# A change to a kernel

A Trainium2 kernel in raw Bass. Each change is traced through the code before it is run; then its result is given, and at the end why.

## The inputs

From the reference program:

~~~python
D_MODEL = 2048
BATCH = 1
SEQ = 512
DEPTH = 1
P_DIM = 256
CHUNK = 64
MIX_WIDTH = D_MODEL
MLSTM_WIDTH = MIX_WIDTH // 2
MLSTM_HEADS = 8
MLSTM_HEAD_DIM = MLSTM_WIDTH // MLSTM_HEADS
QK_CONV = 4
POOL_WIDTH = MIX_WIDTH - MLSTM_WIDTH
POOL_WINDOWS = (2, 4, 8, 16)
POOL_GROUPS = len(POOL_WINDOWS)
POOL_GROUP_WIDTH = POOL_WIDTH // POOL_GROUPS
D_FF = 4 * D_MODEL
IN_COLS = 4 * MLSTM_WIDTH + 2 * MLSTM_HEADS + POOL_WIDTH
SPLITS = [MLSTM_WIDTH, 2 * MLSTM_WIDTH, 3 * MLSTM_WIDTH, 4 * MLSTM_WIDTH,
          4 * MLSTM_WIDTH + MLSTM_HEADS, 4 * MLSTM_WIDTH + 2 * MLSTM_HEADS]
EPS = 1e-6
kernel_name = "hybrid_mlstm_pool_stream_block"
_drawn_inputs = setup_inputs
def setup_inputs(seed: int = 0) -> dict:
    key = jax.random.key(seed)
    ks = jax.random.split(key, 24)
    H = MLSTM_HEADS
    nrm = lambda k, shape, s: jax.random.normal(k, shape, jnp.float32) * s
    gain = lambda k, shape: 1.0 + 0.05 * jax.random.normal(k, shape, jnp.float32)
    f_bias = jnp.linspace(3.0, 6.0, H, dtype=jnp.float32)
    b_gates = jnp.concatenate([
        nrm(ks[3], (DEPTH, H), 0.1),
        f_bias[None, :] + nrm(ks[4], (DEPTH, H), 0.1)], axis=-1)
    return {
        "x": nrm(ks[0], (BATCH, SEQ, D_MODEL), 1.0),
        "p": nrm(ks[1], (DEPTH, BATCH, SEQ, P_DIM), 1.0),
        "w_in": nrm(ks[2], (DEPTH, D_MODEL, IN_COLS), D_MODEL ** -0.5),
        "b_gates": b_gates,
        "w_qk_conv": nrm(ks[5], (DEPTH, QK_CONV, 2 * MLSTM_WIDTH), QK_CONV ** -0.5),
        "g_mlstm": gain(ks[6], (DEPTH, MLSTM_WIDTH)),
        "w_pool": nrm(ks[7], (DEPTH, POOL_GROUPS, POOL_GROUP_WIDTH, POOL_GROUP_WIDTH), POOL_GROUP_WIDTH ** -0.5),
        "pool_scale": gain(ks[8], (DEPTH, POOL_WIDTH)),
        "w_out": nrm(ks[9], (DEPTH, MIX_WIDTH, D_MODEL), MIX_WIDTH ** -0.5),
        "g_mix_pre": gain(ks[10], (DEPTH, D_MODEL)),
        "g_mix_post": gain(ks[11], (DEPTH, D_MODEL)),
        "w_ff1": nrm(ks[12], (DEPTH, D_MODEL, D_FF), D_MODEL ** -0.5),
        "w_ff2": nrm(ks[13], (DEPTH, D_FF, D_MODEL), D_FF ** -0.5),
        "g_ff_pre": gain(ks[14], (DEPTH, D_MODEL)),
        "g_ff_post": gain(ks[15], (DEPTH, D_MODEL)),
        "w_ple_proj": nrm(ks[16], (DEPTH, P_DIM, D_MODEL), P_DIM ** -0.5),
        "w_ple_gate": nrm(ks[17], (DEPTH, D_MODEL, D_MODEL), D_MODEL ** -0.5),
        "g_ple_gate": gain(ks[18], (DEPTH, D_MODEL)),
        "g_ple_post": gain(ks[19], (DEPTH, D_MODEL)),
    }
def setup_inputs(seed=0):
    import zlib
    import numpy as np
    out = dict(_drawn_inputs(seed))
    spreads = {}
    factors = {'g_mlstm': 3.085, 'g_ple_gate': 5.804}
    for name, (base, spread) in spreads.items():
        noise = np.random.default_rng([zlib.crc32(name.encode()), seed]).standard_normal(out[name].shape)
        drawn = base * np.exp(spread * noise) if base else spread * noise
        out[name] = __import__('jax').numpy.asarray(drawn.astype(out[name].dtype))
    for name, factor in factors.items():
        out[name] = (out[name] * factor).astype(out[name].dtype)
    return out
~~~

## The kernel

This version passes the check below. Parts that the changes do not touch are left out, as marked.

~~~python
from contextlib import ExitStack
import concourse.bass as bass
from concourse import mybir
F32 = mybir.dt.float32
F32R = mybir.dt.float32r
ALU = mybir.AluOpType
ACT = mybir.ActivationFunctionType
P = 128
S = 512
D = 2048
KT = D // P
H = 8
HH = H // 2
TT = S // P
NT = 4
CONV = 4
# ... lines 17 to 19 left out
CHUNKS = 8
HT = FF // CHUNKS // P
DEPTH = 4
LEAD = DEPTH - 1
U_V0 = 0
U_GATES = U_V0 + 8
U_O0 = U_GATES + 1
# ... lines 27 to 39 left out
U_FF = U_OUT1 + 24
FF_UNITS = 32
U_P = U_FF + CHUNKS * FF_UNITS
U_PLE = U_P + 1
U_GATE = U_PLE + 4
UNITS = U_GATE + 32
(G_V0, G_O0, G_Q0, G_K0, G_O1, G_V1, G_Q1, G_K1, G_U0, G_U1, G_POOL0, G_POOL1, G_OUT) = range(13)
G_FF = G_OUT + 4
G_PLE = G_FF + 6 * CHUNKS
G_GATE = G_PLE + 4
C_MIX_PRE, C_MIX_POST, C_FF_PRE, C_FF_POST, C_PLE_GATE, C_PLE_POST = (KT * i for i in range(6))
C_MLSTM = 6 * KT
C_POOL = C_MLSTM + H
C_CONV = C_POOL + 8
C_BIAS = C_CONV + 16 * CONV
PARAMS = C_BIAS + 2
OFF = [(0, 1), (0, 2), (0, 3), (1, 2), (1, 3), (2, 3)]
BLOCK = {(j, j): j for j in range(TT)} | {jt: TT + i for i, jt in enumerate(OFF)}
BLOCKS = len(BLOCK)
NEG = -1e30
# ... lines 60 to 71 stand in the diff
def build(nc, stream, x_t, params, out_t):
    ctx = ExitStack()
    with ctx:
        def sem(name):
            return ctx.enter_context(nc.semaphore(name))
        def sb(name, shape, dt=F32, stack=ctx):
            return stack.enter_context(nc.sbuf_tensor(name, shape, dt))
        hb = sb("hb", [P, KT, S])
        xh = sb("xh", [P, KT, S], F32R)
        xl = sb("xl", [P, KT, S], F32R)
        raw = sb("raw", [P, DEPTH, 1024])
        wh = sb("wh", [P, DEPTH, 1024], F32R)
        wl = sb("wl", [P, DEPTH, 1024], F32R)
        tmp = sb("tmp", [P, 2, S])
        row = sb("row", [P, S])
        ssq = sb("ssq", [P, S])
        ident = sb("ident", [P, P])
        ones = sb("ones", [P, P])
        mask = sb("mask", [P, P])
        par = sb("par", [P, PARAMS])
# ... lines 92 to 98 stand in the diff
        den = sb("den", [P, TT])
        cssq = sb("cssq", [P, TT])
        crs = sb("crs", [P, TT])
        mixer = ExitStack()
        with mixer:
            vh = sb("vh", [P, TT, HH, 130], F32R, mixer)
# ... lines 105 to 109 left out
            dw = sb("dw", [P, BLOCKS * P], F32, mixer)
            ph = sb("ph", [P, BLOCKS * P], F32R, mixer)
            pl = sb("pl", [P, BLOCKS * P], F32R, mixer)
        acc = sb("acc", [P, KT, S])
# ... lines 114 to 117 left out
        emb = sb("emb", [P, KT, S])
        ssq2 = sb("ssq2", [P, S])
        ml = ssq[0:H, :]
        cn = tmp[:, 0, :]
        bank = [ctx.enter_context(nc.psum_tensor(f"bank{i}", [P, 512], F32)) for i in range(8)]
# ... lines 123 to 126 left out
        hi_ready = sem("hi_ready")
        lo_ready = sem("lo_ready")
        pieces = sem("pieces")
        tile_read = sem("tile_read")
# ... lines 131 to 133 left out
        sq_ready = sem("sq_ready")
        ss_ready = sem("ss_ready")
# ... lines 136 to 139 left out
        g_sb = sem("g_sb")
        g_tr = sem("g_tr")
        g_ln = sem("g_ln")
        g_x = sem("g_x")
# ... lines 144 to 164 left out
        cn_ready = sem("cn_ready")
        tr_mm = sem("tr_mm")
        cell_ready = sem("cell_ready")
        pool_f = sem("pool_f")
# ... lines 169 to 174 stand in the diff
        p_copied = sem("p_copied")
        ffrow = sem("ffrow")
        ffrow_v = sem("ffrow_v")
        gsig = sem("gsig")
# ... lines 179 to 187 left out
        def linker(eng, chain):
            count = [0]
            def link(*instructions):
                for ins in instructions:
                    ins.then_inc(chain, 1)
                count[0] += len(instructions)
                eng.wait_ge(chain, count[0])
# ... lines 195 to 198 left out
        def _(sp):
            def load(u, first=False):
                sp.dma_start(raw[:, u % DEPTH, :], stream[u]).then_inc(raw_in[u % DEPTH], 16)
            xv = x_t.rearrange("(j k p) t -> j p k t", k=2, p=P)
            for j in range(KT // 2):
# ... lines 204 to 206 left out
                if j == 0:
                    sp.dma_start(par[:, :], params).then_inc(par_in, 16)
            def load_loop(lo, hi):
                with sp.Fori(lo, hi) as i:
                    for s in range(DEPTH):
                        sp.wait_ge(lo_ready, DEPTH * i + (s + 1 - DEPTH))
                        src = stream[bass.ds(DEPTH * i + s, 1)].rearrange("o p n -> p (o n)")
                        sp.dma_start(raw[:, s, :], src).then_inc(raw_in[s], 16)
# ... lines 215 to 218 left out
            for j in range(KT // 2):
                sp.dma_start(hb[:, 2 * j:2 * j + 2, :], xv[j]).then_inc(xr_in, 16)
            load_loop(turn, UNITS // DEPTH)
            ov = out_t.rearrange("(k p) t -> k p t", p=P)
            for m in VECTOR_TILES:
                sp.wait_ge(out_v, VECTOR_TILES.index(m) + 1)
                sp.dma_start(ov[m], hb[:, m, :]).then_inc(stored, 16)
            sp.wait_ge(stored, 16 * KT)
        @block.gpsimd
        def _(pool):
            pool.memset(ones[:, :], 1.0).then_inc(consts, 1)
            pool.memset(eps[:, :], EPS).then_inc(consts, 1)
            pool.memset(ident[:, :], 1.0).then_inc(pool_chain, 1)
            pool.memset(mask[:, :], 0.0).then_inc(pool_chain, 1)
            pool.wait_ge(pool_chain, 2)
            pool.affine_select(out=ident[:, :], in_=ident[:, :], compare_op=ALU.is_equal, fill=0.0,
# ... lines 235 to 245 stand in the diff
                pool.tensor_tensor(acc[:, m, :], acc[:, m, :], row[:, :], ALU.mult).then_inc(pool_chain, 1)
                pool.wait_ge(pool_chain, 3 + i)
                pool.tensor_tensor(hb[:, m, :], hb[:, m, :], acc[:, m, :], ALU.add).then_inc(out_g, 1)
        @block.tensor
        def _(pe):
            held = {}
            def claim(g_, n):
                b = banks_of(g_) + n
                if b in held:
                    pe.wait_ge(tile_read, held[b] + 1)
                held[b] = NT * g_ + n
                return bank[b]
            def three(out, a, b, first, last):
                pe.matmul(out, a[0], b[0], start=first, stop=False)
                pe.matmul(out, a[0], b[1], start=False, stop=False)
                return pe.matmul(out, a[1], b[0], start=False, stop=last)
# ... lines 262 to 272 stand in the diff
                        st, en = first and k == 0, last and k == 1
                        if tokens_out:
                            x = tuple(v[:, n * P:(n + 1) * P] for v in x)
                            mm = three(out[:, :], x, weights(u, k, 0, S), st, en)
                        else:
                            mm = three(out[:, :], weights(u, k, n * P, (n + 1) * P), x, st, en)
                    mm.then_inc(pieces, inc if n == 0 else 1)
            X = (xh, xl)
# ... lines 281 to 285 left out
            def stat(b, src, held_until=None):
                pe.matmul(bank[b][:, :], ones[:, :], src[:, :], start=True, stop=True).then_inc(stat_mm, 1)
            pe.wait_ge(consts, 4)
            for j in range(7):
                unit(U_V0 + j, G_V0, X, (2 * j, 2 * j + 1), (xl_ready, 0), j == 0, False, True)
            pe.wait_ge(ss_ready, KT)
            for t in range(TT):
                pe.matmul(bank[5][:, 2 * t:2 * t + 2], ssq[:, t * P:(t + 1) * P], ones[:, 0:2],
                          start=True, stop=True)
            stat(4, ssq)
# ... lines 296 to 316 stand in the diff
                    tr = pe.transpose(bank[6][:, H * i:H * (i + 1)], column_source(i), ident[0:H, 0:H])
                tr.then_inc(c_tr, 1)
            def column_source(i):
                if i < TT:
                    return tmp[0:H, 0, i * P:(i + 1) * P]
                if i < BLOCKS:
                    o = pair_at(i - TT)
# ... lines 324 to 332 stand in the diff
            group(U_K0, G_K0)
            def R(h):
                pe.wait_ge(sel_ready, h + 1)
                if h:
                    pe.wait_ge(d_ready, h)
                pe.matmul(bank[4][:, :], nsel[:, h % 2, :], ml, start=True, stop=True).then_inc(r_mm, 1)
            def scores(h):
# ... lines 340 to 347 left out
                for j in range(TT):
                    k = (kh[:, hl, j * P:(j + 1) * P], kl[:, hl, j * P:(j + 1) * P])
                    q = (qh[:, hl, j * P:(j + 1) * P], ql[:, hl, j * P:(j + 1) * P])
                    mm = three(bank[5][:, j * P:(j + 1) * P], k, q, True, True)
                mm.then_inc(s_mm, 1)
                for j, b, c in ((0, 6, 0), (1, 7, 0), (2, 7, 2 * P)):
# ... lines 354 to 356 left out
                    mm = three(bank[b][:, c:c + n], k, q, True, True)
# ... lines 358 to 388 left out
            def pool_unit(u, g_, src, need):
                pe.wait_ge(lo_ready, u + 1)
                pe.wait_ge(pool_l, need)
                s = u % DEPTH
                for n in range(NT):
                    out = claim(g_, n)
                    for k in range(2):
                        c = 512 * (n // 2) + 256 * k + P * (n % 2)
                        kt = 2 * (n // 2) + k
                        mm = three(out[:, :], (wh[:, s, c:c + P], wl[:, s, c:c + P]),
                                   (src[0][:, kt, :], src[1][:, kt, :]), k == 0, k == 1)
                    mm.then_inc(pieces, 1)
            pe.wait_ge(cell_ready, H)
            pool_unit(U_POOL0, G_POOL0, (qh, ql), NT)
            need = (xl_ready, XL_MIX)
            pooled = (tile_read, NT * G_POOL0 - H)
            for j in range(4):
                unit(U_OUT0A + j, G_OUT, X, (2 * j, 2 * j + 1), need, j == 0, False)
            pool_unit(U_POOL1, G_POOL1, (kh, kl), 2 * NT)
            for j in range(4):
                unit(U_OUT0B + j, G_OUT, X, (8 + 2 * j, 9 + 2 * j), pooled, False, j == 3)
# ... lines 410 to 416 stand in the diff
                for k in range(2 + NT):
                    for j in range(8 if k < 2 else 4):
                        l = 8 * k + j if k < 2 else 16 + 4 * (k - 2) + j
                        s = (U_FF + l) % DEPTH
                        last = j == (7 if k < 2 else 3)
                        pe.wait_ge(lo_ready, FF_UNITS * c + (U_FF + l + 1))
                        if k < 2:
                            src, need_ = X, (xl_ready, XL_FF + 2 * j + 2)
                        else:
                            src, need_ = (hidh, hidl), (hid_l, HT * c + (2 * j + 2))
                        pe.wait_ge(*need_)
                        b = banks_of(G_FF + k)
                        for n in range(NT):
                            if j == 0:
                                pe.wait_ge(tile_read, NT * 6 * c + (NT * (G_FF + k - 2) + n + 1))
                            for kk in range(2):
                                kt = 2 * j + kk
                                o = S * kk + n * P
                                mm = three(bank[b + n][:, :], (wh[:, s, o:o + P], wl[:, s, o:o + P]),
                                           (src[0][:, kt, :], src[1][:, kt, :]),
                                           j == 0 and kk == 0, last and kk == 1)
                            mm.then_inc(pieces, 1)
# ... lines 439 to 465 stand in the diff
            link = linker(act, act_chain)
            def split(u):
                act.wait_ge(raw_in[u % DEPTH], 16 * (u // DEPTH + 1))
                if u >= DEPTH:
                    act.wait_ge(pieces, 4 * (u - DEPTH + 1))
# ... lines 471 to 495 stand in the diff
                link(inverse_rms(row[:, :], bank[4][:, :]))
                inverse_rms(tokf[:, :], bank[5][:, 0:2 * TT:2]).then_inc(row_ready, 1)
            def v_high(u):
                act.wait_ge(row_ready, 1)
                if u > U_V0 + 7:
                    act.wait_ge(n_mm, HH)
                for t in range(TT):
                    done(u, t)
                    act.activation(vh[:, t, :, 0:P], bank[t][:, :].rearrange("p (h d) -> p h d", h=HH),
                                   ACT.Copy, scale=tokf[:, t:t + 1]).then_inc(vh_ready, 1)
            def forget_ln():
                act.wait_ge(g_x, 1)
                link(act.activation(dw[0:H, 0:S], tmp[0:H, 1, :], ACT.Abs))
                link(act.activation(dw[0:H, 0:S], dw[0:H, 0:S], ACT.Exp, scale=-1.0))
                act.activation(dw[0:H, 0:S], dw[0:H, 0:S], ACT.Ln, bias=1.0).then_inc(g_ln, 1)
            def floor_exp():
                act.wait_ge(c_ready, 1)
                act.activation(colt[:, BLOCKS:, :], colt[:, BLOCKS:, :], ACT.Exp).then_inc(em_ready, 1)
            def sigmoid_o(b):
                for n in range(NT):
                    act.wait_ge(tile_read, NT * (G_O1 if b else G_O0) + n + 1)
                    act.activation(hb[:, HH * b + n, :], hb[:, HH * b + n, :], ACT.Sigmoid).then_inc(sig_ready, 1)
            def silu(i):
                dst = (qh, kh)[(i // NT) % 2]
# ... lines 520 to 525 left out
            def exps(h):
                act.wait_ge(diag_ready, h + 1)
                for j in range(TT):
                    act.activation(dw[:, j * P:(j + 1) * P], dw[:, j * P:(j + 1) * P], ACT.Exp,
                                   bias=colt[:, j, h:h + 1])
                for i, (j, t) in enumerate(OFF):
                    o = (TT + i) * P
                    e = act.activation(dw[:, o:o + P], bank[4][:, t * P:(t + 1) * P], ACT.Exp,
                                       bias=colt[:, TT + i, h:h + 1])
                e.then_inc(d_ready, 1)
            def p_high(h):
                for i, (a, b) in enumerate(P_PARTS):
# ... lines 538 to 540 left out
                    act.activation(ph[:, a:b], dw[:, a:b], ACT.Copy).then_inc(p_h, 1)
# ... lines 542 to 544 left out
            def pool_high(i):
                dst = (qh, kh)[i // NT]
                act.wait_ge(pool_f, i + 1)
                act.activation(dst[:, i % NT, :], tmp[:, i % 2, :], ACT.Copy).then_inc(pool_h, 1)
            def cell_high(kt):
                act.wait_ge(cell_ready, kt + 1)
                act.activation(xh[:, kt, :], hb[:, kt, :], ACT.Copy).then_inc(xh_ready, 1)
            def pooled_high(b, u):
                for n in range(NT):
                    done(u, n)
                    act.activation(xh[:, 8 + NT * b + n, :], bank[4 + n][:, :], ACT.Copy,
                                   scale=g(C_POOL, NT * b + n)).then_inc(xh_ready, 1)
# ... lines 557 to 563 stand in the diff
            def row_stat(n_stat, dst, b):
                act.wait_ge(stat_mm, n_stat)
                return inverse_rms(dst, bank[b][:, :])
            during = {u: [] for u in range(UNITS)}
            before = {u: [] for u in range(UNITS)}
            def at(u, f, *args, first=False):
# ... lines 570 to 593 left out
            before[U_POOL0].insert(0, lambda: act.wait_ge(pieces, 4 * U_POOL0))
# ... lines 595 to 607 left out
            row_stat(2, row[:, :], 3).then_inc(row_ready, 1)
            def hidden(c, j):
                t = HT * c + j
                act.wait_ge(tile_read, 6 * NT * c + (NT * G_FF + j + 1))
                r = tmp[:, j % 2, :]
# ... lines 613 to 664 stand in the diff
                    sigmoid_gate(i, n)
                    if n:
                        final_square(NT * i + n - 1)
                final_square(NT * i + NT - 1)
            for u in range(U_GATE, UNITS):
                j = u - U_GATE
                if j < 8:
                    post_high(3, 2 * j, C_PLE_GATE)
# ... lines 673 to 684 stand in the diff
            for i, m in enumerate(POOL_TILES):
                act.wait_ge(out_g, i + 1)
                act.dma_start(ov[m], hb[:, m, :]).then_inc(stored, 16)
        @block.vector
        def _(dve):
# ... lines 690 to 705 stand in the diff
                 *[dve.memset(win[:, t:t + 1], 1.0 / (t + 1)) for t in range(16)])
            dve.wait_ge(par_in, 16)
            for j in range(8):
                dve.wait_ge(x_in[j], 16)
                for kt in (2 * j, 2 * j + 1):
                    dve.wait_ge(xh_ready, kt + 1)
                    dve.scalar_tensor_tensor(out=xl[:, kt, :], in0=hb[:, kt, :], scalar=g(C_MIX_PRE, kt),
# ... lines 713 to 719 stand in the diff
                    shape = bank[t][:, :].rearrange("p (h d) -> p h d", h=HH)
                    dve.scalar_tensor_tensor(out=vl[:, t, :, 0:P], in0=shape, scalar=tokf[:, t:t + 1],
                                             in1=vh[:, t, :, 0:P].bitcast(F32), op0=ALU.mult,
                                             op1=ALU.subtract).then_inc(tile_read, 1)
            def scaled(u, at_tile):
                for n in range(NT):
                    done(u, n)
                    dve.tensor_tensor(hb[:, at_tile + n, :], bank[n][:, :], row[:, :],
# ... lines 728 to 742 stand in the diff
            bb = dw[0:H, S:2 * S]
            for t in range(TT):
                o = slice(t * P, (t + 1) * P)
                e = dve.tensor_tensor_scan(bb[:, o], ones[0:H, :], fg[:, o], 0.0, ALU.mult, ALU.add)
                link(e)
# ... lines 748 to 757 left out
            for i, (j, t) in enumerate(OFF):
                o, e = pair_at(i), t * P
                src = gi[:, j * P:(j + 1) * P] if t == j + 1 else dw[0:H, pair_at(i - 1):pair_at(i - 1) + P]
# ... lines 761 to 891 left out
            def pool_low(i):
                dst, hi = ((ql, qh), (kl, kh))[i // NT]
# ... lines 894 to 902 left out
            dve.wait_ge(tile_read, NT * (G_U0 + 1))
# ... lines 904 to 906 left out
            for kt in range(H):
                dve.wait_ge(xh_ready, KT + kt + 1)
                dve.tensor_tensor(xl[:, kt, :], hb[:, kt, :], xh[:, kt, :].bitcast(F32),
                                  ALU.subtract).then_inc(xl_ready, 1)
            def pooled_low(b):
                for n in range(NT):
                    kt = 8 + NT * b + n
                    dve.wait_ge(xh_ready, KT + kt + 1)
                    dve.scalar_tensor_tensor(out=xl[:, kt, :], in0=bank[4 + n][:, :],
                                             scalar=g(C_POOL, NT * b + n), in1=xh[:, kt, :].bitcast(F32),
                                             op0=ALU.mult, op1=ALU.subtract).then_inc(tile_read, 1)
            pooled_low(0)
            dve.wait_ge(tile_read, NT * (G_POOL0 + 1))
            pool_half(1)
            pooled_low(1)
            for i in range(NT):
                u = U_OUT0B + 3 + 8 * i
                for n in range(NT):
                    done(u, n)
# ... lines 926 to 960 stand in the diff
                        if k < 2:
                            j = NT * k + n
                            if j >= 2:
                                dve.wait_ge(hid_l, HT * c + (j - 1))
                            dve.tensor_scalar(tmp[:, j % 2, :], b[:, :], 0.0, None, ALU.max)\
                               .then_inc(tile_read, 1)
                            if j:
                                low(j - 1)
                            if j == HT - 1:
                                low(j)
                        else:
# ... lines 972 to 1003 stand in the diff
                    dve.wait_ge(gsig, m + 1)
                    dve.tensor_tensor(acc[:, m, :], acc[:, m, :], emb[:, m, :], ALU.mult)\
                       .then_inc(prod_ready, 1)
                for n in range(NT + 2):
                    m = NT * i + n
                    if n < NT:
                        done(U_GATE + 8 * i + 7, n)
                        dve.tensor_tensor(acc[:, m, :], bank[banks_of(G_GATE + i) + n][:, :], row[:, :],
                                          ALU.mult).then_inc(tile_read, 1)
# ... lines 1013 to 1023 stand in the diff
P_PARTS = [(0, S), (S, S + 3 * P), (S + 3 * P, S + 6 * P)]
VECTOR_TILES = [m for m in range(KT) if m % 3 != 1]
POOL_TILES = [m for m in range(KT) if m % 3 == 1]
# ... lines 1027 to 1059 left out
    par = np.zeros((P, PARAMS), np.float32)
# ... lines 1061 to 1074 left out
~~~

## The check

Each version is built for the chip and then run in the instruction-level simulator with its race detector on. The run must end, and the outputs must be finite and agree with the reference within bounds. A version can fail by a data race, a semaphore race, a deadlock, NaN or inf, wrong values, a read of memory that it has not written, or a refusal by the build. The simulator fills memory that was never written with NaN and refuses most reads of bytes that still belong to an earlier tile.

## Change 1, to the kernel above

~~~diff
--- before.py
+++ after.py
@@ -60,12 +60,15 @@
 XL_MIX = KT
 XL_FF = XL_MIX + H
 XL_GATE = XL_FF + KT
+SQ_X, SQ_MIX, SQ_H, SQ_FF, SQ_G, SQ_END = ((0, 0), (16, 16), (32, 32), (47, 48), (63, 64), (78, 80))
 EXP_MAX = 88.0
 def banks_of(g):
     if g in (G_POOL0, G_POOL1):
         return 4
-    if g < G_OUT or G_PLE <= g < G_GATE:
+    if g < G_OUT:
         return 0
+    if G_PLE <= g < G_GATE:
+        return 4 if g == G_PLE + 2 else 0
     if g >= G_GATE:
         return 4 * ((g - G_GATE + 1) % 2)
     return 4 * ((g - G_OUT) % 2)
@@ -92,7 +95,6 @@
         eps = sb("eps", [P, 1])
         win = sb("win", [P, 16])
         tokf = sb("tokf", [P, TT])
-        gsb = sb("gsb", [P, TT, 2 * H])
         colt = sb("colt", [P, BLOCKS + TT, H])
         mp = sb("mp", [H, TT])
         nsel = sb("nsel", [H, 2, P])
@@ -169,6 +171,7 @@
         pool_h = sem("pool_h")
         pool_l = sem("pool_l")
         h_ready = sem("h_ready")
+        scaled_acc = sem("scaled_acc")
         hid_h = sem("hid_h")
         hid_l = sem("hid_l")
         ff_sq = sem("ff_sq")
@@ -235,11 +238,31 @@
                                base=0, pattern=[[-1, P]], channel_multiplier=1).then_inc(consts, 1)
             pool.affine_select(out=mask[:, :], in_=mask[:, :], compare_op=ALU.is_ge, fill=NEG,
                                base=0, pattern=[[1, P]], channel_multiplier=-1).then_inc(consts, 1)
-            with pool.Fori(0, UNITS // DEPTH) as i:
-                for s in range(DEPTH):
-                    pool.wait_ge(hi_ready, DEPTH * i + s + 1)
-                    pool.tensor_tensor(wl[:, s, :], raw[:, s, :], wh[:, s, :].bitcast(F32),
-                                       ALU.subtract).then_inc(lo_ready, 1)
+            def low(i, s):
+                pool.wait_ge(hi_ready, DEPTH * i + (s + 1))
+                pool.tensor_tensor(wl[:, s, :], raw[:, s, :], wh[:, s, :].bitcast(F32),
+                                   ALU.subtract).then_inc(lo_ready, 1)
+            def low_loop(lo, hi):
+                with pool.Fori(lo, hi) as i:
+                    for s in range(DEPTH):
+                        low(i, s)
+            def low_and_sum(lo, hi, first, base):
+                for u in range(DEPTH * lo, DEPTH * hi):
+                    low(u // DEPTH, u % DEPTH)
+                    if 0 <= u - first < 8:
+                        for kt in (2 * (u - first), 2 * (u - first) + 1):
+                            if kt:
+                                pool.wait_ge(sq_ready, base[0] + kt)
+                                pool.wait_ge(ss_ready, base[1] + kt)
+                                pool.tensor_tensor(ssq[:, :], ssq[:, :], tmp[:, kt % 2, :],
+                                                   ALU.add).then_inc(ss_ready, 1)
+            ff_lo, ff_hi = (U_FF + LEAD) // DEPTH, (U_FF + LEAD + 7) // DEPTH + 1
+            g_lo, g_hi = (U_GATE + LEAD) // DEPTH, (U_GATE + LEAD + 7) // DEPTH + 1
+            low_loop(0, ff_lo)
+            low_and_sum(ff_lo, ff_hi, U_FF + LEAD, SQ_H)
+            low_loop(ff_hi, g_lo)
+            low_and_sum(g_lo, g_hi, U_GATE + LEAD, SQ_G)
+            low_loop(g_hi, UNITS // DEPTH)
             pool.wait_ge(row_ready, 4)
             for i, m in enumerate(POOL_TILES):
                 pool.wait_ge(fin_g, m + 1)
@@ -262,11 +285,14 @@
             def weights(u, k, c0, c1):
                 s = u % DEPTH
                 return (wh[:, s, S * k + c0:S * k + c1], wl[:, s, S * k + c0:S * k + c1])
-            def unit(u, g_, rhs, kts, need=None, first=True, last=True, tokens_out=False, inc=1):
+            def unit(u, g_, rhs, kts, need=None, first=True, last=True, tokens_out=False, inc=1,
+                     busy=None):
                 pe.wait_ge(lo_ready, u + 1)
                 if need:
                     pe.wait_ge(need[0], need[1] + kts[1] + 1)
                 for n in range(NT):
+                    if busy and n == busy[0]:
+                        pe.wait_ge(busy[1], 1)
                     out = claim(g_, n) if first else bank[banks_of(g_) + n]
                     for k, kt in enumerate(kts):
                         x = (rhs[0][:, kt, :], rhs[1][:, kt, :])
@@ -296,21 +322,16 @@
             unit(U_V0 + 7, G_V0, X, (14, 15), (xl_ready, 0), False, True, True)
             pe.wait_ge(lo_ready, U_GATES + 1)
             s = U_GATES % DEPTH
-            for t in range(TT):
-                for kt in range(KT):
-                    a = (xh[:, kt, t * P:(t + 1) * P], xl[:, kt, t * P:(t + 1) * P])
-                    w = (wh[:, s, 2 * H * kt:2 * H * (kt + 1)], wl[:, s, 2 * H * kt:2 * H * (kt + 1)])
-                    mm = three(bank[6][:, 2 * H * t:2 * H * (t + 1)], a, w, kt == 0, kt == KT - 1)
-                if t < TT - 1:
-                    mm.then_inc(pieces, 1)
+            for kt in range(KT):
+                o = 2 * H * kt
+                mm = three(bank[6][:, :], (wh[:, s, o:o + P], wl[:, s, o:o + P]),
+                           (xh[:, kt, :], xl[:, kt, :]), kt == 0, kt == KT - 1)
             mm.then_inc(g_mm, 1)
-            def gates_across():
+            def forget_down():
                 pe.wait_ge(g_sb, 1)
                 pe.wait_ge(row_ready, 1)
-                for b, c in ((7, 0), (5, H)):
-                    for t in range(TT):
-                        tr = pe.transpose(bank[b][0:H, t * P:(t + 1) * P], gsb[:, t, c:c + H], ident[:, :])
-                tr.then_inc(g_tr, 1)
+                pe.matmul(bank[5][0:H, :], ident[0:2 * H, H:2 * H], dw[0:2 * H, 0:S],
+                          start=True, stop=True).then_inc(g_tr, 1)
             def columns_across():
                 pe.wait_ge(c_sb, 1)
                 for i in range(BLOCKS + TT):
@@ -324,9 +345,9 @@
                     return dw[0:H, o:o + P]
                 return tmp[0:H, 1, (i - BLOCKS) * P:(i - BLOCKS + 1) * P]
             for j in range(8):
-                unit(U_O0 + j, G_O0, X, (2 * j, 2 * j + 1), None, j == 0, j == 7, inc=2 if j == 0 else 1)
+                unit(U_O0 + j, G_O0, X, (2 * j, 2 * j + 1), None, j == 0, j == 7, inc=5 if j == 0 else 1)
                 if j == 1:
-                    gates_across()
+                    forget_down()
                 if j == 5:
                     columns_across()
             group(U_Q0, G_Q0)
@@ -410,7 +431,7 @@
             for i in range(3):
                 group(U_OUT1 + 8 * i, G_OUT + 1 + i)
             pe.wait_ge(tile_read, NT * (G_OUT + 3))
-            pe.wait_ge(ss_ready, 2 * KT)
+            pe.wait_ge(ss_ready, SQ_MIX[1] + KT)
             stat(3, ssq)
             pe.wait_ge(row_ready, 2)
             with pe.Fori(0, CHUNKS) as c:
@@ -439,27 +460,30 @@
             for i in range(2):
                 for n in range(NT):
                     held[banks_of(G_PLE - 2 + i) + n] = NT * (G_PLE - 2 + i) + n
-            for n in range(2):
-                pe.wait_ge(tile_read, NT * (G_PLE - 1) + n + 1)
-            pe.wait_ge(ss_ready, 3 * KT)
-            stat(4, ssq)
+            pe.wait_ge(tile_read, NT * (G_PLE - 1) + 3)
+            pe.wait_ge(ss_ready, SQ_H[1] + KT)
+            stat(6, ssq)
             pe.wait_ge(p_copied, 2)
             for i in range(4):
+                if i == 2:
+                    pe.wait_ge(ss_ready, SQ_FF[1] + KT)
+                    pe.wait_ge(tile_read, NT * G_PLE)
+                    stat(7, ssq2)
+                    pe.wait_ge(ffrow, 1)
                 if i == 3:
-                    pe.wait_ge(ss_ready, 4 * KT)
-                    stat(5, ssq2)
-                unit(U_PLE + i, G_PLE + i, X, (KT - 2, KT - 1), None, True, True, inc=5 if i == 0 else 1)
+                    pe.wait_ge(ffrow_v, 1)
+                unit(U_PLE + i, G_PLE + i, X, (KT - 2, KT - 1), None, True, True, inc=5 if i == 0 else 1,
+                     busy=(3, ffrow_v) if i == 2 else None)
             need = (xl_ready, XL_GATE)
-            pe.wait_ge(ffrow, 3)
             group(U_GATE, G_GATE, need)
             pe.wait_ge(tile_read, NT * G_GATE)
-            pe.wait_ge(ss_ready, 5 * KT)
+            pe.wait_ge(ss_ready, SQ_G[1] + KT)
             stat(3, ssq)
             pe.wait_ge(row_ready, 3)
             for i in range(3):
                 group(U_GATE + 8 * (i + 1), G_GATE + 1 + i)
             pe.wait_ge(tile_read, NT * (G_GATE + 3))
-            pe.wait_ge(ss_ready, 6 * KT)
+            pe.wait_ge(ss_ready, SQ_END[1] + KT)
             stat(4, ssq2)
         @block.scalar
         def _(act):
@@ -471,25 +495,31 @@
                 act.activation(wh[:, u % DEPTH, :], raw[:, u % DEPTH, :], ACT.Copy).then_inc(hi_ready, 1)
             def done(u, n):
                 act.wait_ge(pieces, 4 * u + n + 1)
-            sq = [0]
-            def square(src, bar=None):
-                i = sq[0]
-                if i >= 2:
-                    act.wait_ge(ss_ready, i - 1)
-                act.activation(tmp[:, i % 2, :], src, ACT.Square).then_inc(sq_ready, 1)
-                sq[0] += 1
+            def square(src, base, kt):
+                if kt >= 2:
+                    act.wait_ge(ss_ready, base[1] + kt - 1)
+                act.activation(tmp[:, kt % 2, :], src, ACT.Square).then_inc(sq_ready, 1)
+            def square_h(base, kt):
+                if kt == 0:
+                    act.activation(ssq[:, :], hb[:, 0, :], ACT.Square).then_inc(ss_ready, 1)
+                else:
+                    if kt >= 3:
+                        act.wait_ge(ss_ready, base[1] + kt - 1)
+                    act.activation(tmp[:, kt % 2, :], hb[:, kt, :], ACT.Square).then_inc(sq_ready, 1)
             def inverse_rms(dst, src, n=1.0 / D):
                 link(act.activation(dst, src, ACT.Ln, scale=n, bias=eps[:, :]))
                 return act.activation(dst, dst, ACT.Exp, scale=-0.5)
             act.wait_ge(par_in, 16)
+            split(0)
             for j in range(8):
                 act.wait_ge(x_in[j], 16)
                 for kt in (2 * j, 2 * j + 1):
                     act.activation(xh[:, kt, :], hb[:, kt, :], ACT.Copy,
                                    scale=g(C_MIX_PRE, kt)).then_inc(xh_ready, 1)
-                split(j)
+                if j:
+                    split(j)
                 for kt in (2 * j, 2 * j + 1):
-                    square(hb[:, kt, :])
+                    square(hb[:, kt, :], SQ_X, kt)
             def stat_x():
                 act.wait_ge(consts, 4)
                 act.wait_ge(stat_mm, 1)
@@ -557,7 +587,7 @@
             def mix_squares(i):
                 for n in range(NT):
                     act.wait_ge(tile_read, NT * (G_OUT + i) + n + 1)
-                    square(acc[:, NT * i + n, :])
+                    square(acc[:, NT * i + n, :], SQ_MIX, NT * i + n)
             def post_high(stage, kt, col):
                 act.wait_ge(h_ready, KT * (stage - 2) + kt + 1)
                 act.activation(xh[:, kt, :], hb[:, kt, :], ACT.Copy, scale=g(col, kt)).then_inc(xh_ready, 1)
@@ -613,52 +643,63 @@
                 act.activation(r, r, ACT.Square).then_inc(ff_sq, 1)
                 act.wait_ge(ff_sq, t + 1)
                 act.activation(hidh[:, j, :], r, ACT.Copy).then_inc(hid_h, 1)
-            for l in range(FF_UNITS):
-                if l < 8:
-                    post_high(2, 2 * l, C_FF_PRE)
-                    post_high(2, 2 * l + 1, C_FF_PRE)
-                split(U_FF + l + LEAD)
-                if l == 8:
-                    for kt in range(KT):
-                        square(hb[:, kt, :])
-                if l in (8, 16):
-                    for n in range(NT):
-                        j = NT * (l // 8 - 1) + n
-                        hidden(0, j)
-            with act.Fori(1, CHUNKS) as c:
+            def chunk(c, during):
                 for l in range(FF_UNITS):
                     u = U_FF + l + LEAD
+                    if l < 8:
+                        during(l)
                     act.wait_ge(raw_in[u % DEPTH], 16 * FF_UNITS // DEPTH * c + 16 * (u // DEPTH + 1))
                     act.wait_ge(pieces, 4 * FF_UNITS * c + 4 * (u - DEPTH + 1))
                     act.activation(wh[:, u % DEPTH, :], raw[:, u % DEPTH, :], ACT.Copy).then_inc(hi_ready, 1)
                     if l in (8, 16):
                         for n in range(NT):
-                            j = NT * (l // 8 - 1) + n
-                            hidden(c, j)
+                            hidden(c, NT * (l // 8 - 1) + n)
+                    if l < 8:
+                        during(l + 0.5)
+                    elif l > 16:
+                        during(l)
+            def first_chunk(l):
+                k = int(l)
+                for kt in (2 * k, 2 * k + 1):
+                    if k >= 8:
+                        return
+                    if l == k:
+                        post_high(2, kt, C_FF_PRE)
+                    else:
+                        square_h(SQ_H, kt)
+            def ff_squares(i):
+                for n in range(NT):
+                    act.wait_ge(tile_read, NT * (G_PLE - NT + i) + n + 1)
+                    square(acc[:, NT * i + n, :], SQ_FF, NT * i + n)
+            def last_chunk(l):
+                if l in (20, 24, 28):
+                    ff_squares(int(l) // 4 - 5)
+            chunk(0, first_chunk)
+            with act.Fori(1, CHUNKS - 1) as c:
+                chunk(c, lambda l: None)
+            chunk(CHUNKS - 1, last_chunk)
+            ff_squares(NT - 1)
+            split(U_P + LEAD)
             act.wait_ge(stat_mm, 3)
-            act.activation(row[:, :], bank[4][:, :], ACT.Ln, scale=1.0 / D, bias=eps[:, :]).then_inc(ffrow, 1)
-            split(U_P + LEAD)
-            act.wait_ge(tile_read, NT * G_PLE)
-            for u in range(U_PLE, U_GATE):
-                if u < U_PLE + 2:
-                    for m in range(8 * (u - U_PLE), 8 * (u - U_PLE) + 8):
-                        square(acc[:, m, :])
-                split(u + LEAD)
-                if u == U_PLE + 3:
-                    act.wait_ge(ss_ready, 4 * KT)
-                    act.activation(tmp[:, 0, :], row[:, :], ACT.Exp, scale=-2.0).then_inc(ffrow, 1)
-                    act.wait_ge(ffrow_v, 1)
-                    link(act.activation(tmp[:, 1, :], tmp[:, 0, :], ACT.Ln, bias=eps[:, :]))
-                    act.activation(tmp[:, 0, :], tmp[:, 1, :], ACT.Copy, scale=0.5).then_inc(ffrow, 1)
-                    act.wait_ge(ffrow_v, 2)
-                    act.activation(row[:, :], tmp[:, 0, :], ACT.Exp, scale=-1.0).then_inc(ffrow, 1)
+            act.activation(row[:, :], bank[6][:, :], ACT.Ln, scale=1.0 / D, bias=eps[:, :]).then_inc(ffrow, 1)
+            act.wait_ge(ffrow, 1)
+            act.wait_ge(ss_ready, SQ_FF[1] + KT)
+            act.activation(tmp[:, 0, :], row[:, :], ACT.Exp, scale=-2.0).then_inc(ffrow, 1)
+            split(U_PLE + LEAD)
+            split(U_PLE + 1 + LEAD)
+            act.wait_ge(ffrow_v, 1)
+            act.activation(tmp[:, 1, :], tmp[:, 0, :], ACT.Ln, bias=eps[:, :]).then_inc(ffrow, 1)
+            act.wait_ge(ffrow_v, 2)
+            act.activation(row[:, :], tmp[:, 0, :], ACT.Exp, scale=-1.0).then_inc(ffrow, 1)
+            split(U_PLE + 2 + LEAD)
+            split(U_PLE + 3 + LEAD)
             def sigmoid_gate(i, n):
                 m = NT * i + n
                 act.wait_ge(tile_read, NT * (G_GATE + i) + n + 1)
                 act.activation(acc[:, m, :], acc[:, m, :], ACT.Sigmoid).then_inc(gsig, 1)
             def final_square(m):
                 act.wait_ge(prod_ready, m + 1)
-                square(acc[:, m, :])
+                square(acc[:, m, :], SQ_END, m)
                 act.activation(acc[:, m, :], acc[:, m, :], ACT.Copy, scale=g(C_PLE_POST, m)).then_inc(fin_g, 1)
             def gate_group(i):
                 for n in range(NT):
@@ -673,12 +714,13 @@
                     post_high(3, 2 * j + 1, C_PLE_GATE)
                 if u + LEAD < UNITS:
                     split(u + LEAD)
+                if j < 8:
+                    square_h(SQ_G, 2 * j)
+                    square_h(SQ_G, 2 * j + 1)
                 if j == 8:
-                    for kt in range(KT):
-                        square(hb[:, kt, :])
                     row_stat(5, row[:, :], 3).then_inc(row_ready, 1)
-                if j in (10, 17, 25):
-                    gate_group((j - 9) // 8 if j != 10 else 0)
+                if j in (9, 17, 25):
+                    gate_group((j - 9) // 8)
             gate_group(3)
             row_stat(6, row[:, :], 4).then_inc(row_ready, 1)
             ov = out_t.rearrange("(k p) t -> k p t", p=P)
@@ -690,16 +732,13 @@
             link = linker(dve, dve_chain)
             def done(u, n):
                 dve.wait_ge(pieces, 4 * u + n + 1)
-            ss = [0]
-            def add_square(dst):
-                i = ss[0]
-                dve.wait_ge(sq_ready, i + 1)
-                if i % KT == 0:
-                    dve.tensor_copy(dst[:, :], tmp[:, i % 2, :]).then_inc(ss_ready, 1)
+            def add_square(dst, base, kt):
+                dve.wait_ge(sq_ready, base[0] + kt + 1)
+                if kt == 0:
+                    dve.tensor_copy(dst[:, :], tmp[:, 0, :]).then_inc(ss_ready, 1)
                 else:
-                    dve.wait_ge(ss_ready, i)
-                    dve.tensor_tensor(dst[:, :], dst[:, :], tmp[:, i % 2, :], ALU.add).then_inc(ss_ready, 1)
-                ss[0] += 1
+                    dve.wait_ge(ss_ready, base[1] + kt)
+                    dve.tensor_tensor(dst[:, :], dst[:, :], tmp[:, kt % 2, :], ALU.add).then_inc(ss_ready, 1)
             link(*[dve.memset(vh[:, t, :, P:P + 1].bitcast(F32), 1.0) for t in range(TT)],
                  *[dve.memset(vh[:, t, :, P + 1:P + 2].bitcast(F32), 0.0) for t in range(TT)],
                  *[dve.memset(vl[:, t, :, P:P + 2].bitcast(F32), 0.0) for t in range(TT)],
@@ -713,7 +752,7 @@
                                              in1=xh[:, kt, :].bitcast(F32), op0=ALU.mult,
                                              op1=ALU.subtract).then_inc(xl_ready, 1)
                 for kt in (2 * j, 2 * j + 1):
-                    add_square(ssq)
+                    add_square(ssq, SQ_X, kt)
             def v_low(b, u):
                 for t in range(TT):
                     dve.wait_ge(vh_ready, NT * b + t + 1)
@@ -728,15 +767,14 @@
                                       ALU.mult).then_inc(tile_read, 1)
             v_low(0, U_V0 + 7)
             dve.wait_ge(g_mm, 1)
-            for t in range(TT):
-                e = dve.tensor_scalar(gsb[:, t, :], bank[6][:, 2 * H * t:2 * H * (t + 1)],
-                                      tokf[:, t:t + 1], None, ALU.mult)
-            e.then_inc(g_sb, 1)
+            dve.tensor_tensor(dw[0:2 * H, 0:S], bank[6][0:2 * H, :], row[0:2 * H, :], ALU.mult).then_inc(g_sb, 1)
+            gi, fg = tmp[0:H, 0, :], tmp[0:H, 1, :]
+            dve.wait_ge(g_sb, 1)
+            link(dve.tensor_scalar(gi, dw[0:H, 0:S], par[0:H, C_BIAS:C_BIAS + 1], None, ALU.add))
             dve.wait_ge(g_tr, 1)
-            gi, fg = tmp[0:H, 0, :], tmp[0:H, 1, :]
             dve.tensor_scalar(fg, bank[5][0:H, :], par[0:H, C_BIAS + 1:C_BIAS + 2], None,
                               ALU.add).then_inc(g_x, 1)
-            link(dve.tensor_scalar(gi, bank[7][0:H, :], par[0:H, C_BIAS:C_BIAS + 1], None, ALU.add))
+            dve.wait_ge(g_x, 1)
             dve.wait_ge(g_ln, 1)
             link(dve.scalar_tensor_tensor(out=fg, in0=fg, scalar=0.0, in1=dw[0:H, 0:S],
                                           op0=ALU.min, op1=ALU.subtract))
@@ -926,35 +964,42 @@
                     dve.tensor_copy(acc[:, NT * i + n, :], bank[banks_of(G_OUT + i) + n][:, :])\
                        .then_inc(tile_read, 1)
                     if n:
-                        add_square(ssq)
-                add_square(ssq)
-            def post_norm(stage, post, pre):
+                        add_square(ssq, SQ_MIX, NT * i + n - 1)
+                add_square(ssq, SQ_MIX, NT * i + NT - 1)
+            def post_norm(stage, post, pre, between=None):
                 def low(kt):
                     dve.wait_ge(xh_ready, KT * stage + kt + 1)
                     dve.scalar_tensor_tensor(out=xl[:, kt, :], in0=hb[:, kt, :], scalar=g(pre, kt),
                                              in1=xh[:, kt, :].bitcast(F32), op0=ALU.mult,
                                              op1=ALU.subtract).then_inc(xl_ready, 1)
+                def scale(kt):
+                    dve.tensor_tensor(acc[:, kt, :], acc[:, kt, :], row[:, :], ALU.mult).then_inc(scaled_acc, 1)
+                scale(0)
                 for kt in range(KT):
-                    link(dve.tensor_tensor(acc[:, kt, :], acc[:, kt, :], row[:, :], ALU.mult))
+                    if between:
+                        between(kt)
+                    if kt >= 2 or kt == 1:
+                        low(kt - 1)
+                    dve.wait_ge(scaled_acc, KT * (stage - 2) + kt + 1)
                     dve.scalar_tensor_tensor(out=hb[:, kt, :], in0=acc[:, kt, :], scalar=g(post, kt),
                                              in1=hb[:, kt, :], op0=ALU.mult, op1=ALU.add).then_inc(h_ready, 1)
-                    if kt:
-                        low(kt - 1)
+                    if kt + 1 < KT:
+                        scale(kt + 1)
                 low(KT - 1)
             dve.wait_ge(row_ready, 2)
             dve.wait_ge(xr_in, 16 * KT // 2)
             dve.wait_ge(tile_read, NT * G_FF)
             post_norm(2, C_MIX_POST, C_FF_PRE)
-            for kt in range(KT):
-                add_square(ssq)
             link(dve.memset(acc[:, :, :], 0.0))
-            with dve.Fori(0, CHUNKS) as c:
+            def chunk(c, last=False):
                 def low(j):
                     dve.wait_ge(hid_h, HT * c + (j + 1))
                     dve.tensor_tensor(hidl[:, j, :], tmp[:, j % 2, :], hidh[:, j, :].bitcast(F32),
                                       ALU.subtract).then_inc(hid_l, 1)
                 for k in range(2 + NT):
                     u = U_FF + (8 * k + 7 if k < 2 else 16 + 4 * (k - 2) + 3)
+                    if last and k == 5:
+                        copy_p()
                     for n in range(NT):
                         b = bank[banks_of(G_FF + k) + n]
                         dve.wait_ge(pieces, 4 * FF_UNITS * c + (4 * u + n + 1))
@@ -972,32 +1017,38 @@
                             m = NT * (k - 2) + n
                             dve.tensor_tensor(acc[:, m, :], b[:, :], acc[:, m, :], ALU.add)\
                                .then_inc(tile_read, 1)
-            dve.wait_ge(lo_ready, U_P + 1)
-            s = U_P % DEPTH
-            dve.tensor_copy(xh[:, KT - 2:, :], wh[:, s, :].bitcast(F32).rearrange("p (k t) -> p k t", k=2))\
-               .then_inc(p_copied, 1)
-            dve.tensor_copy(xl[:, KT - 2:, :], wl[:, s, :].bitcast(F32).rearrange("p (k t) -> p k t", k=2))\
-               .then_inc(p_copied, 1)
+                            if last and n:
+                                add_square(ssq2, SQ_FF, m - 1)
+                    if last and k >= 2:
+                        add_square(ssq2, SQ_FF, NT * (k - 2) + NT - 1)
+            def copy_p():
+                dve.wait_ge(lo_ready, U_P + 1)
+                s = U_P % DEPTH
+                dve.tensor_copy(xh[:, KT - 2:, :], wh[:, s, :].bitcast(F32).rearrange(
+                    "p (k t) -> p k t", k=2)).then_inc(p_copied, 1)
+                dve.tensor_copy(xl[:, KT - 2:, :], wl[:, s, :].bitcast(F32).rearrange(
+                    "p (k t) -> p k t", k=2)).then_inc(p_copied, 1)
+            dve.wait_ge(ss_ready, SQ_FF[1])
+            with dve.Fori(0, CHUNKS - 1) as c:
+                chunk(c)
+            chunk(CHUNKS - 1, last=True)
             def embedding(i):
                 for n in range(NT):
                     done(U_PLE + i, n)
-                    dve.tensor_copy(emb[:, NT * i + n, :], bank[n][:, :]).then_inc(tile_read, 1)
-            for m in range(KT):
-                add_square(ssq2)
-                if m in (6, 12):
-                    embedding(m // 6 - 1)
-            embedding(2)
+                    dve.tensor_copy(emb[:, NT * i + n, :], bank[banks_of(G_PLE + i) + n][:, :])\
+                       .then_inc(tile_read, 1)
+            embedding(0)
+            embedding(1)
             dve.wait_ge(ffrow, 2)
             dve.wait_ge(stat_mm, 4)
-            dve.scalar_tensor_tensor(out=tmp[:, 0, :], in0=bank[5][:, :], scalar=1.0 / D, in1=tmp[:, 0, :],
+            dve.scalar_tensor_tensor(out=tmp[:, 0, :], in0=bank[7][:, :], scalar=1.0 / D, in1=tmp[:, 0, :],
                                      op0=ALU.mult, op1=ALU.mult).then_inc(ffrow_v, 1)
             dve.wait_ge(ffrow, 3)
-            dve.tensor_tensor(tmp[:, 0, :], tmp[:, 0, :], row[:, :], ALU.add).then_inc(ffrow_v, 1)
-            embedding(3)
+            dve.scalar_tensor_tensor(out=tmp[:, 0, :], in0=tmp[:, 1, :], scalar=0.5, in1=row[:, :],
+                                     op0=ALU.mult, op1=ALU.add).then_inc(ffrow_v, 1)
+            embedding(2)
             dve.wait_ge(ffrow, 4)
-            post_norm(3, C_FF_POST, C_PLE_GATE)
-            for kt in range(KT):
-                add_square(ssq)
+            post_norm(3, C_FF_POST, C_PLE_GATE, between=lambda kt: embedding(3) if kt == 3 else None)
             dve.wait_ge(row_ready, 3)
             for i in range(NT):
                 def product(m):
@@ -1013,11 +1064,16 @@
                     if 1 <= n <= NT:
                         product(m - 1)
                     if n >= 2:
-                        add_square(ssq2)
+                        add_square(ssq2, SQ_END, m - 2)
             dve.wait_ge(row_ready, 4)
-            for m in VECTOR_TILES:
+            def scale(m):
                 dve.wait_ge(fin_g, m + 1)
-                link(dve.tensor_tensor(acc[:, m, :], acc[:, m, :], row[:, :], ALU.mult))
+                dve.tensor_tensor(acc[:, m, :], acc[:, m, :], row[:, :], ALU.mult).then_inc(scaled_acc, 1)
+            scale(VECTOR_TILES[0])
+            for i, m in enumerate(VECTOR_TILES):
+                if i + 1 < len(VECTOR_TILES):
+                    scale(VECTOR_TILES[i + 1])
+                dve.wait_ge(scaled_acc, 2 * KT + i + 1)
                 dve.tensor_tensor(hb[:, m, :], hb[:, m, :], acc[:, m, :], ALU.add).then_inc(out_v, 1)
 def pair_at(i):
     return i * P if i < 4 else 2 * S + (i - 4) * P
~~~

### Trace

1. Hunks in order.
 - `SQ_*` bases for `sq_ready`/`ss_ready`. `banks_of` moves G_PLE+2 to banks 4-7.
 - `gsb` goes and the semaphore `scaled_acc` comes.
 - GpSimd: one loop becomes five parts, two of which sum squares into `ssq`.
 - PE: `unit` gains `busy`; the gates become one 128-row product in bank 6; `forget_down` writes bank 5; O0's first `inc` is 5; the FF statistics move to banks 6 and 7.
 - ACT: `split(0)` first, `square_h`, chunk 0 and chunk 7 peeled, new `ffrow` sequence, gate group 0 at j=9.
 - DVE: gates in `dw`, pipelined `post_norm`, peeled last chunk with `copy_p`, reordered embeddings, pipelined final scaling.

2. Do the bases agree with the increments? X: 16 and 16. MIX: to 32 and 32. In `square_h`, kt=0 increments `ss_ready` only, so H ends at sq 47, ss 48. FF uses `square`: 63 and 64. G: 78 and 80. These are exactly the constants.

3. GpSimd range. `ff_lo=(U_FF+3)//4` and `ff_hi=(U_FF+10)//4+1` enclose units U_FF+3 to U_FF+10 whatever the remainder; the lows before and after stay in order. Low waits `DEPTH*i+(s+1)` are as before.

4. Can the H sums deadlock? At l=0 ACT does `post_high` 0 and 1, split U_FF+3, Square into `ssq` (ss 33), Square 1 into tmp[1] (sq 33). GpSimd after low(U_FF+3) waits sq 33 and ss 33, adds, ss 34. At l=1, kt=2 takes tmp[0] freely and kt=3 waits ss 34, which has come. At l=7, kt=15 waits ss 46, the add of kt=13, made at l=6. The add precedes only lows of later units, whose splits come after these squares. It closes.

5. Is `ssq` or `tmp` still in use when H begins? ACT's `row_stat(2, ...)` waited `stat_mm` 2, and PE issued that after ss 32, so both tmp slots and the old `ssq` are finished with. DVE's first FF write to tmp is behind `dve.wait_ge(ss_ready, SQ_FF[1])`, 48, after every GpSimd read. ACT's `hidden(0,0)` at l=8 waits on that DVE write; splits up to l=8 were already issued, so PE can finish its first group.

6. Who increments `ss_ready`? ACT, GpSimd and DVE all do, but each increment waits on the previous total, or, for a first tile, on `stat_mm` or a later signal. No value can be reached by two orders.

7. Gates. Stationary `wh[:, s, o:o+P]` ends at 240+128=368 of 1024, inside the slot that the split writes whole. Output [128,512] fills one bank. Rows 16-127 are unneeded; DVE reads rows 0-15. Row r is gate column r, so 0-7 are the input gates and 8-15 the forget gates, as `gsb` had them. The padding columns come from a host part left out, but only affect unread rows.

8. Pieces: gates once gave 3 and O0 gave 2 at its start; now 0 and 5. Before the first O0 piece the count is 32, afterwards 37, equal to the old total. A wait on 33-35 would be late, but none is printed.

9. `forget_down`: K=16, stationary `ident[0:16, 8:16]`, moving `dw[0:16, 0:512]`, giving out[m]=dw[8+m]. This moves the forget rows to partition 0, an fp32 product like `stat`. Bank 5 held the token statistic; `pe.wait_ge(row_ready, 1)` follows its reading. `dw` is overwritten by `forget_ln` only after `g_x`, which follows `g_tr`. DVE's `gi` read of `dw` is linked before that. `row` reaches DVE through `vh_ready`, whose producer waits `row_ready`. The DVE multiply takes only one tensor input from PSUM, as the Trainium skill's PSUM page requires.

10. `post_norm`, stage 2: scale(0); kt=0 waits `scaled_acc` 1, writes hb 0, scales 1; kt=1 does low(0), waiting `xh_ready` 33, which ACT gives from `h_ready` 1. At kt=15 the wait is 16. Stage 3 counts 17-32. The final loop waits 33+i with one scale ahead. Each read of a scaled tile has its own wait.

11. Last chunk: does act's tmp[0] square collide with `hidden`? `ff_squares(0)` waits the k=2 `tile_read`; its pieces needed `hid_l` for all eight tiles, so both tmp slots were read. DVE adds tile 0, then tile 1, then `add_square` 0; ACT's third square waits ss 49, just given. Middle k=3 and last k=5 repeat this.

12. `copy_p` at k=5 waits lo U_P+1. That unit is split at l=29, after ff_squares(2) at l=28, which depends only on DVE's k=4. PE's readers of xh/xl 14 and 15 ended with k=1, whose pieces DVE awaited. No cycle.

13. Statistics. `stat(6, ssq)` waits three reads of group k=5: banks 4, 5, 6 are free. `stat(7, ssq2)` waits all four. PLE unit 2 writes bank 6 only after `ffrow` 1 (ACT read bank 6), and bank 7 after `busy` `ffrow_v` 1 (DVE read bank 7). This matters because the skill's PSUM page has a collision per bank and quadrant; both are ordered.

14. Cycle around `ffrow`? PE needs embedding(0) for PLE 1, then runs stat 7. ACT splits U_PLE+3 and U_PLE+4, needing only PLE 0. DVE does embeddings 0 and 1, needs `ffrow` 2 (ACT, after ss 64) and `stat_mm` 4, raises `ffrow_v` 1. ACT Ln gives 3, DVE adds row giving `ffrow_v` 2, ACT writes row giving 4. The formula 0.5*Ln+row is the old one. Splits U_PLE+5 and +6 need PLE 1 and PLE 2, now released. PLE 3 uses U_PLE+3, already split.

15. Gate phase. Embedding(3) at kt=3 waits PLE 3, so xh 14 is rewritten only after its reads. G_GATE takes banks 4-7 after embedding(2) via `held`; G_GATE+1 takes 0-3 after embedding(3). stat 3 waits `tile_read` NT*G_GATE and ss 80. Group 1 waits `row_ready` 3, given at j=8; at j=9 the split needs unit 8, which is then free. `gate_group(0)` alternates with DVE products as before.

16. Start: `split(0)` waits raw_in[0] alone. The SP lines that issue it are partly left out, but that load does not depend on ACT.

17. No fault found in the printed code. The riskiest access is GpSimd's read of `tmp` beside DVE's FF use, closed by `dve.wait_ge(ss_ready, SQ_FF[1])`. Remaining doubt lies in left-out lines that might use `gsb` or schedule ACT. The forecast is a pass.

Verdict before the run: it passes the check (chance of passing: 82 in 100).

### Result

The version passed the check.

## Why change 1 passed

A near version failed with a semaphore race:

~~~text
SemaphoreRace: Pool (I-200) increments semaphore 115:lo_ready from 1 to 2 and is not ordered after SP (I-9252)'s wait for it >= 1, which can be met by DVE (I-7646) (incremented it to 1) and also by this update: on hardware the wait may pass after either.
~~~

From that version to this one:

~~~diff
--- before.py
+++ after.py
@@ -257,9 +257,7 @@
                                 pool.tensor_tensor(ssq[:, :], ssq[:, :], tmp[:, kt % 2, :],
                                                    ALU.add).then_inc(ss_ready, 1)
-            for s in range(1, DEPTH):
-                low(0, s)
             ff_lo, ff_hi = (U_FF + LEAD) // DEPTH, (U_FF + LEAD + 7) // DEPTH + 1
             g_lo, g_hi = (U_GATE + LEAD) // DEPTH, (U_GATE + LEAD + 7) // DEPTH + 1
-            low_loop(1, ff_lo)
+            low_loop(0, ff_lo)
             low_and_sum(ff_lo, ff_hi, U_FF + LEAD, SQ_H)
             low_loop(ff_hi, g_lo)
@@ -746,7 +744,4 @@
                  *[dve.memset(vl[:, t, :, P:P + 2].bitcast(F32), 0.0) for t in range(TT)],
                  *[dve.memset(win[:, t:t + 1], 1.0 / (t + 1)) for t in range(16)])
-            dve.wait_ge(hi_ready, 1)
-            dve.tensor_tensor(wl[:, 0, :], raw[:, 0, :], wh[:, 0, :].bitcast(F32),
-                              ALU.subtract).then_inc(lo_ready, 1)
             dve.wait_ge(par_in, 16)
             for j in range(8):
@@ -1034,4 +1029,5 @@
                 dve.tensor_copy(xl[:, KT - 2:, :], wl[:, s, :].bitcast(F32).rearrange(
                     "p (k t) -> p k t", k=2)).then_inc(p_copied, 1)
+            dve.wait_ge(ss_ready, SQ_FF[1])
             with dve.Fori(0, CHUNKS - 1) as c:
                 chunk(c)
~~~

The place that could most easily break is `lo_ready`, because the change splits the Pool loop into five parts and peels other loops. SP reuses a raw slot on `sp.wait_ge(lo_ready, DEPTH * i + (s + 1 - DEPTH))`. At `i` 1 and `s` 0 that is a wait for 1, which must mean that unit 0's low part has read `raw[:, 0, :]`.

In this version `low_loop(0, ff_lo)` and the parts after it keep every printed increment of `lo_ready` on Pool, in unit order. So the count names the unit.

The near version let DVE compute unit 0 and increment `lo_ready`, while Pool began at `low(0, s)` for `s` 1. That Pool instruction waits only on `hi_ready` 2, never on DVE. The message fits: SP's wait for 1 was met by DVE, and Pool's step from 1 to 2 could equally meet it. SP could then overwrite slot 0 before DVE had read it. The deciding rule comes from the message: an increment that a wait did not count but that can also meet it must be ordered after that wait or after the increments that it counted, and Pool's was ordered after neither.

The same diff adds `dve.wait_ge(ss_ready, SQ_FF[1])`, which keeps DVE's first feed-forward writes to `tmp` behind Pool's sums. Its absence would likely be a data race (not run alone).

On a chip. No chip run of this version is shown, and a pass in the simulator leaves that open.

The trace in hindsight. The forecast was right. The deciding risk, who increments `lo_ready`, was not tested as such: step 3 says the lows "stay in order", and step 6 asks the one-writer question of `ss_ready` only. Steps 4 and 5 do close the new H sums: recounted, `kt` 15 waits 46, given by the add of `kt` 13, and DVE waits 48. The bases of step 2 (47/48, 63/64, 78/80) and the pieces total 37 of step 8 also recount. Steps 7, 16 and 17 lean on left-out lines: the host's gate packing, SP's first loads, and possible uses of `gsb` or the ACT schedule. The result settles those doubts for the simulator.

To carry over. When work on a counted stream is divided into several loops or moved between engines, check for each wait on its semaphore that every increment it does not count is ordered after the wait or after the increments it counts, and that a reused scratch buffer has a wait covering the engine that newly reads it.
